# A change to a kernel

A Trainium2 kernel in raw Bass. Each change is traced through the code before it is run; then its result is given, and at the end why.

## The inputs

From the reference program:

~~~python
D_MODEL = 1024
BATCH = 1
SEQ = 256
DEPTH = 2
RMS_EPS = 1e-6
D_FF = 2816
SSD_WIDTH = D_MODEL
SSD_HEADDIM = 64
SSD_HEADS = SSD_WIDTH // SSD_HEADDIM
SSD_GROUPS = 2
SSD_HPG = SSD_HEADS // SSD_GROUPS
SSD_STATE = 128
SSD_CONV = 5
SSD_CHUNK = 128
SSD_XBC = SSD_WIDTH + 2 * SSD_GROUPS * SSD_STATE
MLA_HEADS = 8
MLA_Q_LORA = D_MODEL // 4
MLA_KV_LORA = D_MODEL // 8
MLA_NOPE = 64
MLA_ROPE = 32
MLA_QK = MLA_NOPE + MLA_ROPE
MLA_V = 64
MLA_WIDTH = MLA_HEADS * MLA_V
ROPE_BASE = 10000.0
ATTN_BLOCK = 128
CONV_WIDTH = D_MODEL // 2
CONV_GROUPS = 8
CONV_K = 3
D_MIX = SSD_WIDTH + MLA_WIDTH + CONV_WIDTH
IN_SIZES = (SSD_WIDTH, SSD_XBC, 2 * SSD_HEADS, MLA_Q_LORA, MLA_KV_LORA, MLA_ROPE, CONV_WIDTH, CONV_WIDTH, CONV_WIDTH)
D_IN = SSD_WIDTH + SSD_XBC + 2 * SSD_HEADS + MLA_Q_LORA + MLA_KV_LORA + MLA_ROPE + 3 * CONV_WIDTH
A_HEADS = 8
A_HEAD_DIM = 64
A_V_DIM = 2 * A_HEAD_DIM
A_WIDTH = A_HEADS * A_V_DIM
B_HEADS = 8
B_QK_DIM = 64
B_V_DIM = 128
CHUNK = 64
def setup_inputs(seed=0):
    out = dict(first_inputs(seed))
    for name, value in second_inputs(seed + 1).items():
        if name != "x":
            out[name + "_2"] = value
    return out
def setup_inputs(seed=0):
    import zlib
    import numpy as np
    out = dict(_drawn_inputs(seed))
    spreads = {}
    factors = {'mla_q_head_norm': 2.903,
     'norm_g_2': 7.29,
     'q_norm_g_2': 8.0,
     'k_norm_g_2': 8.0,
     'lambda_qk_2': 4.959,
     'attn_norm_g_2': 8.0,
     'conv_b_2': 31.373,
     'igate_b_2': 64.0,
     'mlstm_norm_g_2': 8.0}
    for name, (base, spread) in spreads.items():
        noise = np.random.default_rng([zlib.crc32(name.encode()), seed]).standard_normal(out[name].shape)
        drawn = base * np.exp(spread * noise) if base else spread * noise
        out[name] = __import__('jax').numpy.asarray(drawn.astype(out[name].dtype))
    for name, factor in factors.items():
        out[name] = (out[name] * factor).astype(out[name].dtype)
    return out
~~~

## The kernel

This version passes the check below. Parts that the changes do not touch are left out, as marked.

~~~python
from contextlib import ExitStack
import concourse.bass as bass
import numpy as np
from concourse import mybir
F32 = mybir.dt.float32
F32R = mybir.dt.float32r
I32 = mybir.dt.int32
ALU = mybir.AluOpType
ACT = mybir.ActivationFunctionType
AX = mybir.AxisListType
D = 1024
S = 256
FF = 2816
L = 2
EPS = 1e-6
# ... lines 16 to 32 left out
def offsets(items):
    at, out = 0, {}
# ... lines 35 to 39 left out
COL_AT, NCOL = offsets(COLS)
ROW_AT, NROW = offsets(ROWS)
# ... lines 42 to 70 left out
class Queues:
# ... lines 72 to 86 left out
    def _add(self, s, waits):
        todo = list(waits)
        while todo:
# ... lines 90 to 124 left out
class Program:
    def __init__(self, nc, ctx, io, stages, plan=None):
# ... lines 127 to 129 left out
        self.plan = [] if plan is None else plan
        self.taken = self.sent = self.split = 0
        self.raw_free = [None] * NRAW
        self.split_free = [None] * NSPLIT
        self.blocks = {}
        at = 0
        self.w_at = []
        for b in self.plan:
            self.w_at.append(at)
            at += 128 * b[3] * b[5]
        self.side, self.back = [], []
        self.pairs = [(0, 1), (2, 3), (4, 5)]
        self.tset = [6, 7]
        self.npair = self.ntr = self.stat_at = 0
        self.bank_free = [None] * 8
        self.nstage = 0
        self.allocate()
    def P(self, f, *w):
        return self.q.put("pe", f, *w)
    def V(self, f, *w):
        return self.q.put("dve", f, *w)
    def A(self, f, *w):
        return self.q.put("act", f, *w)
    def G(self, f, *w):
        return self.q.put("pool", f, *w)
# ... lines 155 to 161 left out
    def arena(self, name, shape, at, dt=F32, base=None):
# ... lines 163 to 165 left out
        off = (self.arena0 if base is None else base) + at
        assert off + n <= self.nc.sbuf_usable_end, (name, off + n - self.nc.sbuf_usable_end)
        return self.nc.alloc_sbuf_tensor_at(name, shape, dt, offset=off), at + (n + 31) // 32 * 32
    def allocate(self):
# ... lines 170 to 174 left out
        self.XTH = self.fixed("XTH", [128, 8, S], F32R)
        self.XTL = self.fixed("XTL", [128, 8, S], F32R)
# ... lines 177 to 190 left out
        self.EYE, self.LE, self.GE, self.LT, self.GT, self.BLK64, self.NEG, self.ONE = (
# ... lines 192 to 194 left out
        self.PS = [self.ctx.enter_context(self.nc.psum_tensor(f"bank{i}", [128, 512], F32)) for i in range(8)]
        mk = lambda n, s, a, dt=F32, base=None: self.arena(n, s, a, dt, base)
        self.FR, a = mk("FR", [128, 11264], 0, F32R)
        self.SG, a = mk("SG", [128, 2, 2, 512], a)
        self.H, a = mk("H", [128, 2, 2, 512], a)
        self.QTQ, _ = mk("QTQ", [96, 8, S], 0)
        self.QTK, _ = mk("QTK", [96, 8, S], 16384)
        m = 32768
        self.XBG, m = mk("XBG", [128, 2, 4, 260], m)
        self.XC, m = mk("XC", [128, 12, S], m)
        p1 = m
        self.SM, m = mk("SM", [128, 2, 448], m)
# ... lines 207 to 212 left out
        self.DA, m = mk("DA", [128, 2, 2, 128], m)
        self.DT, m = mk("DT", [128, 2, 32], m)
        self.SPT, m = mk("SPT", [128, 7, 64], m)
        self.EX, m = mk("EX", [128, 128], m)
        self.RBC, m = mk("RBC", [128, 2, S], m)
        self.LBH, m = mk("LBH", [128, 512], m, F32R)
        p4 = m
        self.CH, m = mk("CHC", [128, 4, S], m)
        self.PR, m = mk("PR", [128, 4, 258], m)
        self.CW, m = mk("CW", [128, 4, S], m)
# ... lines 223 to 252 left out
        self.BC, h = mk("BC", [128, 8, S], h)
# ... lines 254 to 265 left out
        self.RBC2, h = mk("RBC2", [128, 2, S], h)
        self.SQ, _ = mk("SQ", [128, 2, D], 0, base=self.xn_at)
    def col(self, name, l, i=0, n=1):
        at = COL_AT[name, l] + i
        return self.COL[:, at:at + n]
    def row(self, name, l, n):
        at = ROW_AT[name, l]
        return self.ROW[:, at:at + n]
# ... lines 274 to 279 left out
    def ahead(self):
# ... lines 281 to 283 left out
        while self.split < min(n, self.taken + NSPLIT):
            while self.sent < min(n, self.split + NRAW):
                j = self.sent
                _, _, _, nk, _, w = self.plan[j]
                at, size = self.w_at[j], nk * w
                src = self.io["WALL"][at:at + 128 * size].rearrange("(p n) -> p n", p=128)
                dst = self.RAW[:, j % NRAW, 0:size]
                self.blocks[j] = self.q.dma("sp", f"w{j % NRAW}", lambda e, d=dst, s=src: e.dma_start(d, s),
# ... lines 292 to 298 left out
            a = self.A(lambda e, hi=hi, raw=raw: e.activation(hi, raw, ACT.Copy), landed, self.split_free[j % NSPLIT])
            b = self.V(lambda e, hi=hi, lo=lo, raw=raw: e.tensor_tensor(lo, raw, hi.bitcast(F32), ALU.subtract),
# ... lines 301 to 309 left out
        self.ahead()
        nk, w = what[3], what[5]
        v = lambda t: t[:, j % NSPLIT, 0:nk * w].rearrange("p (k n) -> p k n", k=nk)
        return v(self.WH), v(self.WL), self.blocks.pop((j, "s"), None)
    def used(self, step):
        self.split_free[self.taken % NSPLIT] = step
        self.taken += 1
        self.ahead()
    def pair(self):
        self.npair += 1
        return self.pairs[self.npair % len(self.pairs)]
    def tbank(self):
        self.ntr += 1
        return self.tset[self.ntr % len(self.tset)]
    def free(self, banks, *steps):
        for x in (banks if isinstance(banks, (list, tuple)) else [banks]):
            self.bank_free[x] = list(steps)
    def run(self, gen):
        while True:
            try:
                next(gen)
                self.work()
            except StopIteration as e:
                return e.value
    def fill(self, n):
        while n and self.side:
            try:
                next(self.side[0])
                self.work()
                n -= 1
            except StopIteration:
                self.side.pop(0)
        if not self.side:
            self.work()
    def work(self):
        while self.back:
            try:
                return next(self.back[0])
            except StopIteration:
                self.back.pop(0)
    def settle(self):
        while self.back:
            self.work()
    def drain(self):
        while self.side:
            self.fill(1)
    def mm(self, out, lhs, rhs, start, stop, *w):
        return self.P(lambda e: e.matmul(out, lhs, rhs, start=start, stop=stop, skip_group_check=True), *w)
    def tr(self, out, in_, rows, *w):
        return self.P(lambda e: e.transpose(out, in_, self.EYE[0:rows, 0:rows]), *w)
    def lin(self, name, l, c0, w, xh, xl, ks, step, ready):
        b = self.pair()
        for k0 in ks[::step]:
            hi, lo, made = self.take(name, l, k0, step, c0, w)
            for kk in range(step):
                k = k0 + kk
                for t in range(2):
                    o = self.PS[b[t]][:, 0:w]
                    s = slice(128 * t, 128 * t + 128)
                    st = k == ks[0]
                    self.mm(o, xh[:, k, s], hi[:, kk, :], st, False, made, ready(k), self.bank_free[b[t]] if st else None)
                    self.mm(o, xl[:, k, s], hi[:, kk, :], False, False)
                    m = self.mm(o, xh[:, k, s], lo[:, kk, :], False, k == ks[-1])
            self.used(m)
            yield
        return b, m
    def lin_x(self, name, l, c0, w=512):
        return self.lin(name, l, c0, w, self.XTH, self.XTL, list(range(8)), 2, lambda k: self.xt[k])
    def lin_feat(self, name, l, c0):
        b = self.pair()
        for k0 in range(0, 8, 2):
            hi, lo, made = self.take(name, l, k0, 2, c0, 512)
            for kk in range(2):
                k = k0 + kk
                for c in range(4):
                    o = self.PS[b[c // 2]][:, 256 * (c % 2):256 * (c % 2) + 256]
                    f = slice(128 * c, 128 * c + 128)
                    st = k == 0 and c % 2 == 0
                    self.mm(o, hi[:, kk, f], self.XTH[:, k, :], st, False, made, self.xt[k],
                            self.bank_free[b[c // 2]] if st else None)
                    self.mm(o, hi[:, kk, f], self.XTL[:, k, :], False, False)
                    m = self.mm(o, lo[:, kk, f], self.XTH[:, k, :], False, k == 7)
            self.used(m)
            yield
        return b, m
    def power(self, out, in_, scale, bias, expo, *w):
        n = out.shape[1]
        a = self.V(lambda e: e.tensor_scalar(out, in_, scale, bias, ALU.mult, ALU.add), *w)
        return self.G(lambda e: e.tensor_tensor(out, out, self.HM[:, 0:n], ALU.pow), a)
    def split_T(self, bank, cols, hi, lo, scales, *w):
        n = len(scales)
        width = cols // n
        last = []
        for i, g in enumerate(scales):
            p = self.PS[bank][:, i * width:(i + 1) * width]
            h, x = hi[:, i * width:(i + 1) * width], lo[:, i * width:(i + 1) * width]
            if g is None:
                a = self.A(lambda e, h=h, p=p: e.activation(h, p, ACT.Copy), *w)
            else:
                a = self.A(lambda e, h=h, p=p, g=g: e.activation(h, p, ACT.Copy, scale=g), *w)
            last.append((a, h, x, p, g))
        end = []
        for i, (a, h, x, p, g) in enumerate(last):
            aw = last[-1][0]
            if g is None:
                end.append(self.V(lambda e, h=h, x=x, p=p: e.tensor_tensor(x, p, h.bitcast(F32), ALU.subtract), aw))
            else:
                end.append(self.V(lambda e, h=h, x=x, p=p, g=g: e.scalar_tensor_tensor(
                    x, p, g, h.bitcast(F32), ALU.mult, ALU.subtract), aw))
        self.free(bank, end[-1])
        return [last[-1][0], end[-1]]
    def to_T(self, src, nchunk, hi, lo, gains, ready):
        done = []
        for c in range(0, nchunk, 2):
            b = self.tbank()
            m = min(2, nchunk - c)
            for i in range(m):
                for t in range(2):
                    s = self.tr(self.PS[b][:, 256 * i + 128 * t:256 * i + 128 * t + 128],
                                src[:, t, 128 * (c + i):128 * (c + i) + 128], 128, ready[t], self.bank_free[b])
            h = hi[:, c:c + m, :].rearrange("p c s -> p (c s)")
            x = lo[:, c:c + m, :].rearrange("p c s -> p (c s)")
            done.append(self.split_T(b, 256 * m, h, x, gains[c:c + m], s))
        return [d for d in done for d in d]
    def new_x(self, n, ready):
# ... lines 435 to 442 left out
        at = 8 * self.nstage
        for c in range(4 * n, 4 * n + 4, 2):
            d = self.to_T2(c, [self.col(name, st[1], c), self.col(name, st[1], c + 1)], ready)
            self.xt[c] = self.xt[c + 1] = d
        for t in range(2):
            o = self.SS[:, at + 2 * t + n:at + 2 * t + n + 1]
            self.x_sq.append(self.A(lambda e, o=o, t=t, n=n: e.activation(
                self.JUNK[:, :], self.X[:, t, 512 * n:512 * n + 512], ACT.Square, accum_out=o), ready[t], self.x_sq[-1:]))
        if n == 1:
            r = self.SS[:, at + 4:at + 6]
            i = self.SS[:, at:at + 4].rearrange("p (t n) -> p t n", t=2)
            v = self.V(lambda e, r=r, i=i: e.tensor_tensor(r, i[:, :, 0], i[:, :, 1], ALU.add), self.x_sq)
            self.rstd = r
            self.rstd_ready = self.power(r, r, 1.0 / D, EPS, -0.5, v)
            self.x_sq = self.x_sq[-1:]
    def to_T2(self, c, gains, ready):
        b = self.tbank()
        for i in range(2):
            for t in range(2):
                s = self.tr(self.PS[b][:, 256 * i + 128 * t:256 * i + 128 * t + 128],
                            self.X[:, t, 128 * (c + i):128 * (c + i) + 128], 128, ready[t], self.bank_free[b])
# ... lines 464 to 466 left out
    def rstd_rows(self, dst):
        tb = self.tbank()
        v = []
        for t in range(2):
            v.append(self.V(lambda e, t=t, r=self.rstd: e.tensor_scalar(
                dst[:, 1, 128 * t:128 * t + 128], self.EYE, r[:, t:t + 1], None, ALU.mult), self.rstd_ready))
        for t in range(2):
            s = self.mm(self.PS[tb][:, 128 * t:128 * t + 128], self.ONE, dst[:, 1, 128 * t:128 * t + 128], t == 0, True,
                        v, self.bank_free[tb])
        a = self.A(lambda e: e.activation(dst[:, 0, :], self.PS[tb][:, 0:256], ACT.Copy), s)
        self.free(tb, a)
        return self.A(lambda e: e.activation(dst[:, 1, :], dst[:, 0, :], ACT.Square), a)
# ... lines 479 to 490 left out
    def ffn(self, l, which):
# ... lines 492 to 495 left out
        done = {}
# ... lines 497 to 529 left out
    def softplus(self, x, out, T, n, *w):
        c = [T[:, i, 0:n] for i in range(5)]
        m = self.V(lambda e: e.scalar_tensor_tensor(c[0], x, -1.0, x, ALU.mult, ALU.max), *w)
        e_ = self.A(lambda e: e.activation(c[1], c[0], ACT.Exp, scale=-1.0), m)
        yield
        v = self.V(lambda e: e.tensor_scalar(c[2], c[1], 2.0, None, ALU.add), e_)
        v = self.V(lambda e: e.reciprocal(c[2], c[2]), v)
        v = self.V(lambda e: e.tensor_tensor(c[3], c[1], c[2], ALU.mult), v)
        v = self.V(lambda e: e.tensor_tensor(c[2], c[3], c[3], ALU.mult), v)
        v = self.V(lambda e: e.tensor_scalar(c[4], c[2], 1.0 / 17, None, ALU.mult), v)
        yield
        for k in range(7, 0, -1):
            if k == 3:
                yield
            v = self.V(lambda e, k=k: e.scalar_tensor_tensor(c[4], c[4], 1.0 / (2 * k + 1), c[2], ALU.add, ALU.mult), v)
        v = self.V(lambda e: e.scalar_tensor_tensor(c[4], c[4], 1.0, c[3], ALU.add, ALU.mult), v)
        v = self.V(lambda e: e.tensor_scalar(c[0], x, 0.0, None, ALU.max), v)
        return self.V(lambda e: e.scalar_tensor_tensor(out, c[4], 2.0, c[0], ALU.mult, ALU.add), v)
    def rope_tables(self):
        s = self.sb_pos
        T = self.XN
# ... lines 551 to 565 left out
        for which, shift in ((0, np.pi / 2), (1, 0.0)):
            k = T[:, 0, 128:224]
            r = T[:, 0, 256:352]
            v = self.V(lambda e, s=shift: e.tensor_scalar(k, ang, 1 / two_pi, s / two_pi, ALU.mult, ALU.add), v)
            v = self.V(lambda e: e.tensor_scalar(k, k, 12582912.0, -12582912.0, ALU.add, ALU.add), v)
            v = self.V(lambda e: e.scalar_tensor_tensor(r, k, -parts[0], ang, ALU.mult, ALU.add), v)
            for c in parts[1:]:
                v = self.V(lambda e, c=c: e.scalar_tensor_tensor(r, k, -c, r, ALU.mult, ALU.add), v)
            yield
            v = self.V(lambda e, s=shift: e.tensor_scalar(r, r, float(s), HALF, ALU.add, ALU.min), v)
# ... lines 576 to 580 left out
    def setup(self):
# ... lines 582 to 600 left out
        self.back.append(self.rope_tables())
# ... lines 602 to 606 left out
    def head_norm(self, src, sq, n, width, *w):
        st = self.stat(n)
        a = self.A(lambda e: e.activation(sq, src, ACT.Square), *w)
        v = self.V(lambda e: e.tensor_reduce(st, sq.rearrange("p (n w) -> p n w", n=n), AX.X, ALU.add), a)
        return st, self.power(st, st, 1.0 / width, EPS, -0.5, v)
    def mix(self, l):
        q = self.q
# ... lines 614 to 621 stand in the diff
        b, m = self.run(self.lin_x("w_in", l, 2560, 448))
        sm = []
        for t in range(2):
# ... lines 625 to 630 stand in the diff
            b, m = yield from self.lin_feat("w_in", l, c0)
# ... lines 632 to 642 stand in the diff
                src = self.XBG[:, i, c, :]
                w = lambda tap, ch=ch: self.col("ssd_conv_w", l, 12 * tap + ch)
                v = self.V(lambda e, o=o, src=src, w=w, ch=ch: e.tensor_scalar(
                    o, src[:, 0:256], w(0), self.col("ssd_conv_b", l, ch), ALU.mult, ALU.add), ev)
                for tap in range(1, 5):
# ... lines 648 to 657 stand in the diff
            r2 = self.RBC[:, 1, :].unsqueeze(1).to_broadcast([128, 2, S])
            ch = []
            for h in range(2):
                v = self.V(lambda e, h=h, b=b: e.tensor_tensor(
                    self.CH[:, 2 * h:2 * h + 2, :], self.PS[b[h]][:, :].rearrange("p (c s) -> p c s", c=2), r2, ALU.mult), m, rbc)
                self.free(b[h], v)
                ch.append(v)
            b, m = yield from self.lin_feat("w_in", l, 4032)
            pr = []
            for h in range(2):
                v = self.V(lambda e, h=h, b=b: e.tensor_tensor(
                    self.PR[:, 2 * h:2 * h + 2, 1:257], self.PS[b[h]][:, :].rearrange("p (c s) -> p c s", c=2),
# ... lines 670 to 676 stand in the diff
                v = self.V(lambda e, o=o, c=c, w=w: e.tensor_scalar(o, self.PR[:, c, 0:256], w(0), None, ALU.mult), pr)
# ... lines 678 to 693 stand in the diff
                b, m = yield from self.lin_x("w_in", l, 512 * n)
                for t in range(2):
                    a = self.A(lambda e, t=t, n=n, b=b: e.activation(
                        self.ZS[:, t, 512 * n:512 * n + 512], self.PS[b[t]][:, :], ACT.Silu, scale=rs[:, t:t + 1]), m, rsr)
# ... lines 698 to 703 stand in the diff
            a1 = self.A(lambda e, t=t, s1=s1: e.activation(self.QK[:, t, 0:3, :].rearrange("p a b -> p (a b)")[:, 0:256],
                                                     self.SM[:, t, 32:288], ACT.Square, accum_out=s1), sm)
            a2 = self.A(lambda e, t=t, s2=s2: e.activation(self.QK[:, t, 3:5, :].rearrange("p a b -> p (a b)")[:, 0:128],
                                                     self.SM[:, t, 288:416], ACT.Square, accum_out=s2), sm)
            r1 = self.power(s1, s1, 1.0 / 256, EPS, -0.5, a1)
            r2 = self.power(s2, s2, 1.0 / 128, EPS, -0.5, a2)
# ... lines 710 to 716 stand in the diff
        lat = self.to_T(src, 3, lh, ll, [self.col("mla_q_norm", l, 0), self.col("mla_q_norm", l, 1),
                                         self.col("mla_kv_norm", l)], rq)
        self.fill(1)
        qk_w = []
        for c0, w in ((0, 512), (512, 256)):
            b, m = self.run(self.lin("mla_w_uq", l, c0, w, lh, ll, [0, 1], 2, lambda k: lat))
            for t in range(2):
                a = self.A(lambda e, t=t, b=b, c0=c0, w=w: e.activation(
                    self.QK[:, t, 0:8, :].rearrange("p a b -> p (a b)")[:, c0:c0 + w], self.PS[b[t]][:, 0:w], ACT.Copy), m)
# ... lines 726 to 728 left out
        for n in range(2):
            b, m = self.run(self.lin("mla_w_ukv", l, 512 * n, 512, lh2, ll2, [0], 1, lambda k: lat))
            for t in range(2):
                p = self.PS[b[t]][:, :].rearrange("p (h x) -> p h x", h=4)
                self.A(lambda e, t=t, n=n, p=p: e.activation(self.QK[:, t, 8 + 4 * n:12 + 4 * n, 0:64], p[:, :, 0:64], ACT.Copy), m)
                a = self.A(lambda e, t=t, n=n, p=p: e.activation(
                    self.MV[:, t, 256 * n:256 * n + 256].rearrange("p (h x) -> p h x", h=4), p[:, :, 64:128], ACT.Copy), m)
                self.free(b[t], a)
                qk_w.append(a)
        for t in range(2):
            qk_w.append(self.G(lambda e, t=t: e.tensor_copy(
                self.QK[:, t, 8:16, 64:96], self.SM[:, t, 416:448].unsqueeze(1).to_broadcast([128, 8, 32])), sm))
        qk_ready = []
        for t in range(2):
# ... lines 743 to 745 left out
            a = self.A(lambda e, flat=flat, sq=sq: e.activation(sq, flat, ACT.Square), qk_w, qk_ready)
            self.fill(1)
            v = self.V(lambda e, st=st, sq=sq: e.tensor_reduce(st, sq.rearrange("p (n w) -> p n w", n=16), AX.X, ALU.add), a)
            r = self.power(st, st, 1.0 / 96, EPS, -0.5, v)
            self.fill(1)
            v = self.V(lambda e, t=t, st=st: e.tensor_tensor(self.QK[:, t, :, :], self.QK[:, t, :, :],
                                                  st.unsqueeze(2).to_broadcast([128, 16, 96]), ALU.mult), r)
            for i, nm in ((0, "mla_q_head_norm"), (8, "mla_k_head_norm")):
                v = self.V(lambda e, t=t, i=i, nm=nm: e.tensor_tensor(
                    self.QK[:, t, i:i + 8, :], self.QK[:, t, i:i + 8, :],
                    self.row(nm, l, 96).unsqueeze(1).to_broadcast([128, 8, 96]), ALU.mult), v)
            self.fill(1)
            cos = self.ROPE[:, t, 0:16].unsqueeze(1).to_broadcast([128, 16, 16])
            sin = self.ROPE[:, t, 48:64].unsqueeze(1).to_broadcast([128, 16, 16])
            x1, x2 = self.QK[:, t, :, 64:80], self.QK[:, t, :, 80:96]
            v = self.rotate(x1, x2, cos, sin, [self.XN[:, t, 256 * i:256 * i + 256].rearrange("p (a b) -> p a b", a=16)
# ... lines 762 to 781 stand in the diff
                for t in range(2):
                    s = self.tr(self.PS[b][0:96, 256 * i + 128 * t:256 * i + 128 * t + 128],
                                self.QK[:, t, g + i, :], 128, qk_ready, self.bank_free[b])
            o = (self.QTQ, self.QTK)[g // 8][:, g % 8:g % 8 + 2, :]
            a = self.A(lambda e, o=o, b=b: e.activation(o.rearrange("p a s -> p (a s)"), self.PS[b][0:96, :], ACT.Copy), s)
            self.free(b, a)
            qt.append(a)
# ... lines 789 to 802 stand in the diff
            mx = self.stat(2)
            v = self.V(lambda e, b=b, mx=mx: e.tensor_reduce(
                mx, self.PS[b][:, :].rearrange("p (t k) -> p t k", t=2), AX.X, ALU.max), s)
            v = self.V(lambda e, mx=mx: e.tensor_scalar(mx, mx, -SC, None, ALU.mult), v)
            i = h % 2
            for t in range(2):
                a = self.A(lambda e, t=t, b=b, mx=mx, i=i, h=h: e.activation(
                    self.MP[:, i, t, :], self.PS[b][:, 256 * t:256 * t + 256], ACT.Exp, bias=mx[:, t:t + 1], scale=SC,
# ... lines 811 to 813 left out
        def flip(h):
            i = h % 2
            tb = self.tbank()
            for t in range(2):
                for kt in range(2):
                    s = self.tr(self.PS[tb][:, 256 * kt + 128 * t:256 * kt + 128 * t + 128],
                                self.MP[:, i, t, 128 * kt:128 * kt + 128], 128, state[h], self.bank_free[tb])
# ... lines 821 to 825 left out
        def values(h):
            i = h % 2
            for t in range(2):
                for kt in range(2):
                    s = self.mm(self.PS[2 + t][:, 64 * h:64 * h + 64], self.MPT[:, i, kt, 128 * t:128 * t + 128],
# ... lines 831 to 834 left out
        for h in range(10):
# ... lines 836 to 839 left out
            self.fill(1)
            if 1 <= h < 9:
                flip(h - 1)
            self.fill(1)
        r = self.V(lambda e: e.reciprocal(sums, sums), state.get("x"), q.last("act"))
        mo = []
        for t in range(2):
            v = self.V(lambda e, t=t: e.tensor_tensor(
                self.MO[:, t, :].rearrange("p (h x) -> p h x", h=8), self.PS[2 + t][:, :].rearrange("p (h x) -> p h x", h=8),
                sums[:, 8 * t:8 * t + 8].unsqueeze(2).to_broadcast([128, 8, 64]), ALU.mult), r, s)
            self.free(2 + t, v)
            st, r2 = self.head_norm(self.MO[:, t, :], self.XN[:, 0, 512 * t:512 * t + 512], 8, 64, v)
            self.fill(1)
            v = self.V(lambda e, t=t, st=st: e.tensor_tensor(
# ... lines 854 to 886 stand in the diff
        for dst, src, i in ((self.RB[64:128, :], self.io["SELC"][0], 1), (self.LBH[0:64, :], self.io["LBC"][0], 2)):
            rbz.append(q.dma("pool", f"s{i}", lambda e, dst=dst, src=src: e.dma_start(dst, src), last))
        tb = self.tbank()
        for t in range(2):
            for d in range(2):
                s = self.mm(self.PS[tb][:, 256 * t + 128 * d:256 * t + 128 * d + 128], self.DA[:, t, d, :],
                            (self.LE, self.GE)[d], t == 0 and d == 0, True, self.bank_free[tb], da)
        ps = self.PS[tb]
        a1 = self.A(lambda e: e.activation(self.LBH[64:128, :], ps[64:128, :], ACT.Copy), s, rbz)
        a2 = self.A(lambda e: e.activation(self.RB[0:64, 0:512], ps[0:64, :], ACT.Copy), s)
        v1 = self.V(lambda e: e.tensor_tensor(self.AC[32:64, :], ps[32:64, :], self.RB[32:64, 0:512].bitcast(F32), ALU.subtract), a2)
        v0 = self.V(lambda e: e.tensor_copy(self.AC[0:32, :], self.RB[0:32, 0:512].bitcast(F32)), v1)
        v2 = self.V(lambda e: e.tensor_tensor(self.LBH[96:128, :], ps[96:128, :], self.LBH[96:128, :].bitcast(F32), ALU.subtract), a1, v0)
        self.free(tb, v2)
        ac, lb = [v0, v1], [a1, v2]
        tb = self.tbank()
        for t in range(2):
            for d in range(2):
                at = 64 * t + 32 * d
                s = self.mm(self.PS[tb][:, at:at + 16], (self.LE, self.GE)[d], self.DA[:, t, d, 0:16],
                            t == 0 and d == 0, True, self.bank_free[tb])
                s = self.mm(self.PS[tb][:, at + 16:at + 32], (self.GT, self.LT)[d], self.DA[:, t, d, 0:16], False, True)
        ex = self.A(lambda e, tb=tb: e.activation(self.EX[:, :], self.PS[tb][:, 0:128], ACT.Exp), s)
        self.free(tb, ex)
        xs_ready = [[], []]
        for t in range(2):
            for c in range(0, 8, 4):
                tb = self.tbank()
                for i in range(4):
                    s = self.tr(self.PS[tb][:, 128 * i:128 * i + 128], self.XC[:, c + i, 128 * t:128 * t + 128], 128,
                                self.xc, self.bank_free[tb])
                a = self.A(lambda e, t=t, c=c, tb=tb: e.activation(self.XS[:, t, 128 * c:128 * c + 512], self.PS[tb][:, :], ACT.Copy), s)
                self.free(tb, a)
                xs_ready[t].append(a)
        tb = self.tbank()
        for t in range(2):
            for g in range(2):
                s = self.tr(self.PS[tb][:, 256 * t + 128 * g:256 * t + 128 * g + 128],
                            self.XC[:, 8 + g, 128 * t:128 * t + 128], 128, self.xc, self.bank_free[tb])
        btk = self.A(lambda e, tb=tb: e.activation(self.BTK[:, :, :].rearrange("p t n -> p (t n)"), self.PS[tb][:, :], ACT.Copy), s)
        self.free(tb, btk)
        tb = self.tbank()
        for t in range(2):
            for g in range(2):
                ts = slice(128 * t, 128 * t + 128)
                s = self.mm(self.PS[tb][:, 256 * t + 128 * g:256 * t + 128 * g + 128], self.XC[:, 8 + g, ts],
                            self.XC[:, 10 + g, ts], t == 0 and g == 0, True, self.bank_free[tb])
        cb = []
        for d, msk in ((0, self.LE), (1, self.GE)):
            cb.append(self.V(lambda e, d=d, msk=msk, tb=tb: e.tensor_tensor(
                self.CBM[:, d, :, :, :].rearrange("p t g s -> p (t g) s"), self.PS[tb][:, :].rearrange("p (a s) -> p a s", a=4),
                msk.unsqueeze(1).to_broadcast([128, 4, 128]), ALU.mult), s))
        self.free(tb, cb[-1])
        out_pair = {}
        def wout(n):
            ks = [12, 13, 14, 15, 8, 9, 10, 11] + list(range(8))
            b = self.pair()
            for k0 in ks[::2]:
                hi, lo, made = self.take("w_out", l, k0, 2, 512 * n, 512)
                for k in (k0, k0 + 1):
                    for t in range(2):
                        o = self.PS[b[t]][:, :]
                        s = slice(128 * t, 128 * t + 128)
                        self.mm(o, mh[:, k, s], hi[:, k - k0, :], k == 12, False, made, y_done[k],
                                self.bank_free[b[t]] if k == 12 else None)
                        self.mm(o, ml[:, k, s], hi[:, k - k0, :], False, False)
                        m = self.mm(o, mh[:, k, s], lo[:, k - k0, :], False, k == 7)
# ... lines 954 to 959 stand in the diff
            return self.G(lambda e: e.tensor_tensor(
                self.XD[:, d, :].rearrange("p (h x) -> p h x", h=16), self.XS[:, t, :].rearrange("p (h x) -> p h x", h=16),
                self.DT[:, t, 16 * d:16 * d + 16].unsqueeze(2).to_broadcast([128, 16, 64]), ALU.mult), *w)
        rb_step = {}
        rb_read = [None] * 4
        def seg_rows(n):
            k, hq = n // 4, n % 4
            rb_step[n] = self.G(lambda e: e.tensor_tensor(
                self.RB[0:64, 512 * hq:512 * hq + 512].rearrange("p (h s) -> p h s", h=4),
                self.SEL[0:64, 512 * hq:512 * hq + 512].rearrange("p (h s) -> p h s", h=4),
                self.AC[0:64, 128 * k:128 * k + 128].unsqueeze(1).to_broadcast([64, 4, 128]), ALU.mult),
# ... lines 971 to 976 left out
        for d, t in ((1, 1), (0, 0)):
            x_ = xd(t, d, xs_ready)
            at = 64 * t + 32 * d + 16
            g_ = self.G(lambda e, d=d, at=at: e.tensor_tensor(
                self.XDD[:, :].rearrange("p (h x) -> p h x", h=16), self.XD[:, d, :].rearrange("p (h x) -> p h x", h=16),
                self.EX[:, at:at + 16].unsqueeze(2).to_broadcast([128, 16, 64]), ALU.mult), x_, ex, prev)
            for g in range(2):
                b = 2 + g
                s = self.mm(self.PS[b][:, :], self.BTK[:, t, 128 * g:128 * g + 128], self.XDD[:, 512 * g:512 * g + 512],
                            True, True, g_, btk, self.bank_free[b])
                prev = s
                a = self.A(lambda e, d=d, g=g, b=b: e.activation(self.STT[:, d, 512 * g:512 * g + 512], self.PS[b][:, :], ACT.Copy), s)
# ... lines 989 to 998 left out
        def seg(n):
            k, hq = n // 4, n % 4
            t, d, i, b = k // 2, k % 2, n % 4, 2 + n % 2
            s = self.mm(self.PS[b][:, :], self.LBH[:, 128 * k:128 * k + 128], self.RB[:, 512 * hq:512 * hq + 512],
                        True, True, rb_step[n], lb, rbz, self.bank_free[b])
# ... lines 1004 to 1007 left out
            if n % 2:
                v = self.A(lambda e, e_=e_, b=b: e.activation(e_, self.PS[b][:, :], ACT.Relu, scale=-1.0), s, et_free[i])
# ... lines 1010 to 1014 left out
            a = self.A(lambda e, e_=e_, sg=sg: e.activation(e_, e_, ACT.Exp, scale=sg), v)
            g = hq // 2
            made[n] = self.V(lambda e, e_=e_, d=d, t=t, g=g: e.tensor_tensor(
                e_.rearrange("p (h s) -> p h s", h=4), e_.rearrange("p (h s) -> p h s", h=4),
                self.CBM[:, d, t, g, :].unsqueeze(1).to_broadcast([128, 4, 128]), ALU.mult), a, cb)
        def apply(n):
# ... lines 1021 to 1024 left out
            for hh in range(4):
                h = 4 * hq + hh
                s = self.mm(self.PS[g][:, 64 * (h % 8):64 * (h % 8) + 64], e_[:, 128 * hh:128 * hh + 128],
# ... lines 1028 to 1032 left out
        def finish(t):
            nonlocal yt_free
            d = 1 - t
            at = 64 * t + 32 * d
# ... lines 1037 to 1078 left out
        self.tset = [6, 7]
# ... lines 1080 to 1083 left out
        self.pairs = [(0, 1), (2, 3)]
        self.add_x(lambda n: w0 if n == 0 else wout(1), 1.0)
        self.pairs = [(0, 1), (2, 3), (4, 5)]
# ... lines 1087 to 1094 left out
    def flip_x(self, src, c0, c1, hi, lo, gains, ready, *w):
        done = []
# ... lines 1097 to 1107 left out
    def hyb(self, l):
# ... lines 1109 to 1114 left out
        for dst, src, i in ((self.RB2[64:128, :], self.io["SELC"][1], 1), (self.LBM[0:64, :], self.io["LBC"][1][:, 0:256], 2)):
# ... lines 1116 to 1120 left out
        self.pairs = [(4, 5), (6, 7)]
        self.tset = [3]
# ... lines 1123 to 1132 left out
        rbc = self.rstd_rows(self.RBC2)
# ... lines 1134 to 1146 left out
        def bqk(g, c0):
            b, m = yield from self.lin_feat("w_in_2", l, c0)
            rb = self.RBC2[:, 0, :].unsqueeze(1).to_broadcast([128, 2, S])
            ev = []
# ... lines 1151 to 1157 left out
        def conv(g, ev):
            for c in range(4 * g, 4 * g + 4):
                w = lambda tap, c=c: self.col("conv_w_2", l, 8 * tap + c)
                v = self.V(lambda e, c=c, w=w: e.tensor_scalar(self.BC[:, c, :], self.BX[:, c, 0:256], w(0),
                                                               self.col("conv_b_2", l, c), ALU.mult, ALU.add), ev)
                for tap in (1, 2, 3):
                    v = self.V(lambda e, c=c, w=w, tap=tap: e.scalar_tensor_tensor(
                        self.BC[:, c, :], self.BX[:, c, tap:tap + 256], w(tap), self.BC[:, c, :], ALU.mult, ALU.add), v)
                cv.append(v)
                yield
            if g == 1:
                for i in range(2):
                    o = self.BC[:, 4 * i:4 * i + 4, :]
                    bc.append(self.A(lambda e, o=o: e.activation(o, o, ACT.Silu), cv))
        cv = []
        def chain():
# ... lines 1174 to 1208 left out
            rb = []
# ... lines 1210 to 1225 left out
        ev = [[], []]
# ... lines 1227 to 1239 left out
        def qk_post(j):
            nm = ("q_norm_g_2", "k_norm_g_2")[j]
            rd = []
            for t in range(2):
                src = qh[j][:, t, :]
# ... lines 1245 to 1362 left out
        self.side = [qk_lin(0), qk_lin(1), gate(2048, self.VA, ACT.Copy, va, got), bos(),
                     gate(8208, self.GA, ACT.Sigmoid, ga, heads_done), gate(3072, self.AZ, ACT.Silu, az, qd[1]), bz(),
                     gate(9232, self.GB, ACT.Sigmoid, gb, heads_done), wb()]
# ... lines 1366 to 1371 left out
        def num(h, i, v):
            for t in range(2):
                o = self.PS[2][:, 130 * t:130 * t + 129]
                for st in range(t + 1):
                    at = 128 * t if st == 0 else 256
# ... lines 1377 to 1384 left out
        for h in range(8):
            i = 2 * (h % 2)
            lo_, c = 64 * (h % 2), h // 2
            for st in range(2):
                at, t0, w = (0, 0, 256) if st == 0 else (256, 128, 128)
                s2 = self.mm(self.PS[1][:, at:at + w], self.LBM[:, 128 * st:128 * st + 128],
                             self.RB2[:, 256 * h + t0:256 * h + t0 + w], st == 0, st == 1, seg_ready, ld, self.bank_free[1])
            for st in range(2):
                at, t0, w = (0, 0, 256) if st == 0 else (256, 128, 128)
# ... lines 1394 to 1454 left out
        for h in range(8):
# ... lines 1456 to 1465 left out
            sm = self.stat(4)
# ... lines 1467 to 1472 left out
            for r in range(2):
                for t, c0, c1 in ((0, 0, 128), (1, 128, 384)):
                    a1 = self.A(lambda e, r=r, t=t, c0=c0, c1=c1, i=i, mx=mx, sm=sm: e.activation(
                        self.PA[:, i, r, c0:c1], self.PS[r][:, c0:c1], ACT.Exp, bias=mx[:, 3 * r + t:3 * r + t + 1],
                        scale=0.125, accum_out=sm[:, 2 * t + r:2 * t + r + 1]), v, pf)
# ... lines 1478 to 1513 left out
        self.drain()
        self.settle()
        self.tset = [0, 1, 2, 3]
# ... lines 1517 to 1535 left out
        self.pairs = [(0, 1), (2, 3), (4, 5)]
        self.tset = [6, 7]
# ... lines 1538 to 1555 left out
def dram(nc, arrays):
    io = {n: nc.dram_tensor(f"in_{n}_dram", a.shape, mybir.dt.from_np(a.dtype), kind="ExternalInput").ap()
          for n, a in arrays.items()}
    io["out"] = nc.dram_tensor("out_0_dram", (1, S, D), F32, kind="ExternalOutput").ap()
# ... lines 1560 to 1599 left out
~~~

## The check

Each version is built for the chip and then run in the instruction-level simulator with its race detector on. The run must end, and the outputs must be finite and agree with the reference within bounds. A version can fail by a data race, a semaphore race, a deadlock, NaN or inf, wrong values, a read of memory that it has not written, or a refusal by the build. The simulator fills memory that was never written with NaN and refuses most reads of bytes that still belong to an earlier tile. The race detector takes semaphore waits and drains, with what follows from them, as order. Queue order serves between TensorE's matmuls and transposes, except in the row-tile case below; on another engine it does not order a compute instruction's write after an earlier compute instruction's read, whatever the distance. It also counts as data races, when nothing orders them, two engines on one PSUM bank and 32-partition quadrant, reads included; two matmuls from different row tiles of one tiling mode into one bank and quadrant; and two Pool instructions in which different Q7 cores both read or both write the same 16 partitions, the cores being counted from each operand's start partition. A wait on an engine's compute instruction covers its earlier compute instructions. Most reads of SBUF or PSUM bytes last written under another tensor's name are refused, padding included.

## Change 1, to the kernel above

~~~diff
--- before.py
+++ after.py
@@ -614,8 +614,8 @@
         self.settle()
         xt_last = self.barrier()
         rs, rsr = self.rstd, self.rstd_ready
-        rbc = self.rstd_rows(self.RBC)
-        self.pairs = [(4, 5), (2, 3)]
+        self.pairs = [(4, 5), (6, 7)]
+        self.tset = [0, 1]
         pads = [self.V(lambda e, i=i: e.memset(self.XBG[:, i, :, :], 0.0)) for i in range(2)]
         pads.append(self.V(lambda e: e.memset(self.DA[:, :, :, :], 0.0)))
         pads.append(self.V(lambda e: e.memset(self.PR[:, :, :], 0.0)))
@@ -625,6 +625,7 @@
             sm.append(self.A(lambda e, t=t, b=b: e.activation(self.SM[:, t, :], self.PS[b[t]][:, 0:448], ACT.Copy,
                                                               scale=rs[:, t:t + 1]), m, rsr))
             self.free(b[t], sm[t])
+        rbc = self.rstd_rows(self.RBC)
         conv_free = [None, None]
         self.xc = []
         def xbc(g, c0):
@@ -632,11 +633,17 @@
             i = g % 2
             ev = []
             rb = self.RBC[:, 0, :].unsqueeze(1).to_broadcast([128, 2, S])
+            while g == 2 and not conved:
+                self.work()
             for h in range(2):
                 ev.append(self.V(lambda e, h=h, b=b: e.tensor_tensor(
                     self.XBG[:, i, 2 * h:2 * h + 2, 2:258],
                     self.PS[b[h]][:, :].rearrange("p (c s) -> p c s", c=2), rb, ALU.mult), m, conv_free[i], pads, rbc))
                 self.free(b[h], ev[h])
+            self.back.append(conv(g, ev))
+        conved = []
+        def conv(g, ev):
+            i = g % 2
             for c in range(4):
                 ch = 4 * g + c
                 o = self.XC[:, ch, :]
@@ -648,10 +655,12 @@
                     v = self.V(lambda e, o=o, src=src, w=w, tap=tap: e.scalar_tensor_tensor(
                         o, src[:, tap:tap + 256], w(tap), o, ALU.mult, ALU.add), v)
                 conv_free[i] = v
-                if c < 3:
-                    yield
-            o = self.XC[:, 4 * g:4 * g + 4, :]
-            self.xc.append(self.A(lambda e, o=o: e.activation(o, o, ACT.Silu), v))
+                yield
+            conved.append(v)
+            if g == 2:
+                for i in range(3):
+                    o = self.XC[:, 4 * i:4 * i + 4, :]
+                    self.xc.append(self.A(lambda e, o=o: e.activation(o, o, ACT.Silu), conved))
         yc = []
         def gated():
             b, m = yield from self.lin_feat("w_in", l, 3008)
@@ -670,7 +679,18 @@
                     self.CH[:, 2 * h:2 * h + 2, :], ALU.mult), m, ch, pads)
                 self.free(b[h], v)
                 pr.append(v)
-            cv = []
+            self.back.append(conv2(pr))
+            b, m = yield from self.lin_feat("w_in", l, 3520)
+            while not cv:
+                self.work()
+            for h in range(2):
+                w_ = self.CW[:, 2 * h:2 * h + 2, :].rearrange("p c s -> p (c s)")
+                y = self.V(lambda e, h=h, b=b, w_=w_: e.tensor_tensor(w_, self.PS[b[h]][:, :], w_, ALU.mult), m, cv)
+                self.free(b[h], y)
+                yc.append(y)
+            self.back.append(conv_norm())
+        cv = []
+        def conv2(pr):
             for c in range(4):
                 w = lambda tap, c=c: self.col("conv_w", l, 4 * tap + c)
                 o = self.CW[:, c, :]
@@ -678,16 +698,38 @@
                 for tap in (1, 2):
                     v = self.V(lambda e, o=o, c=c, w=w, tap=tap: e.scalar_tensor_tensor(
                         o, self.PR[:, c, tap:tap + 256], w(tap), o, ALU.mult, ALU.add), v)
-                if c % 2:
-                    yield
+                yield
             rb = self.RBC[:, 0, :].unsqueeze(1).to_broadcast([128, 4, S])
-            v = self.G(lambda e: e.tensor_tensor(self.CW[:, :, :], self.CW[:, :, :], rb, ALU.mult), v)
-            b, m = yield from self.lin_feat("w_in", l, 3520)
+            cv.append(self.G(lambda e: e.tensor_tensor(self.CW[:, :, :], self.CW[:, :, :], rb, ALU.mult), v))
+        def conv_norm():
+            sqc = self.A(lambda e: e.activation(self.CH[:, :, :], self.CW[:, :, :], ACT.Square), yc)
+            cr = []
+            yield
             for h in range(2):
+                tb = self.tbank()
+                s = self.mm(self.PS[tb][:, :], self.BLK64, self.CH[:, 2 * h:2 * h + 2, :].rearrange("p c s -> p (c s)"),
+                            True, True, sqc, self.bank_free[tb])
+                o = self.PR[:, :, :].rearrange("p c s -> p (c s)")[:, 512 * h:512 * h + 512]
+                a = self.A(lambda e, o=o, tb=tb: e.activation(o, self.PS[tb][:, :], ACT.Copy, scale=1.0 / 64, bias=EPS), s, yc)
+                self.free(tb, a)
+                a = self.A(lambda e, o=o: e.activation(o, o, ACT.Sqrt), a)
+                yield
+                v = self.V(lambda e, o=o: e.reciprocal(o, o), a)
                 w_ = self.CW[:, 2 * h:2 * h + 2, :].rearrange("p c s -> p (c s)")
-                y = self.V(lambda e, h=h, b=b, w_=w_: e.tensor_tensor(w_, self.PS[b[h]][:, :], w_, ALU.mult), m, v)
-                self.free(b[h], y)
-                yc.append(y)
+                v = self.V(lambda e, o=o, w_=w_: e.tensor_tensor(w_, w_, o, ALU.mult), v)
+                cr.append(v)
+                yield
+            for c in range(4):
+                g = self.col("conv_out_norm", l, c)
+                a = self.A(lambda e, c=c, g=g: e.activation(mh[:, 12 + c, :], self.CW[:, c, :], ACT.Copy, scale=g), cr)
+                v = self.V(lambda e, c=c, g=g: e.scalar_tensor_tensor(
+                    ml[:, 12 + c, :], self.CW[:, c, :], g, mh[:, 12 + c, :].bitcast(F32), ALU.mult, ALU.subtract), a)
+                y_done[12 + c] = [a, v]
+                yield
+        mh = self.FR[:, 0:4096].rearrange("p (c s) -> p c s", s=S)
+        ml = self.FR[:, 4096:8192].rearrange("p (c s) -> p c s", s=S)
+        y_done = {}
+        qt = []
         zs = [[], []]
         def z():
             for n in range(2):
@@ -698,6 +740,21 @@
                     self.free(b[t], a)
                     zs[t].append(a)
         self.side = [xbc(0, 1024), xbc(1, 1536), xbc(2, 2048), gated(), z()]
+        da = []
+        def decay():
+            v = self.V(lambda e: e.tensor_tensor(
+                self.SPT[:, 6, :].rearrange("p (t n) -> p t n", t=2), self.SM[:, :, 0:32],
+                self.row("ssd_dt_bias", l, 32).unsqueeze(1).to_broadcast([128, 2, 32]), ALU.add), sm)
+            dt = yield from self.softplus(self.SPT[:, 6, :], self.DT[:, :, :].rearrange("p t n -> p (t n)"), self.SPT, 64, v)
+            ea = self.A(lambda e: e.activation(self.SPT[:, 5, 0:32], self.row("ssd_a_log", l, 32), ACT.Exp))
+            for d in range(2):
+                src = self.DT[:, :, 16 * d:16 * d + 16]
+                a_ = self.SPT[:, 5, 16 * d:16 * d + 16].unsqueeze(1).to_broadcast([128, 2, 16])
+                v = self.V(lambda e, d=d, src=src, a_=a_: e.tensor_tensor(self.DA[:, :, d, 64:80], src, a_, ALU.mult), dt, ea, pads)
+                for at, sgn in ((96, 1.0), (0, -1.0), (32, -1.0)):
+                    da.append(self.V(lambda e, d=d, at=at, sgn=sgn: e.tensor_scalar(
+                        self.DA[:, :, d, at:at + 16], self.DA[:, :, d, 64:80], sgn, None, ALU.mult), v))
+        self.back.append(decay())
         rq = []
         for t in range(2):
             s1, s2 = self.stat(1), self.stat(1)
@@ -710,7 +767,7 @@
             v1 = self.V(lambda e, t=t, s1=s1: e.tensor_scalar(self.MP[:, t, 0, :], self.SM[:, t, 32:288], s1, None, ALU.mult), r1)
             v2 = self.V(lambda e, t=t, s2=s2: e.tensor_scalar(self.MP[:, t, 1, 0:128], self.SM[:, t, 288:416], s2, None, ALU.mult), r2)
             rq.append([v1, v2])
-        self.fill(4)
+        self.fill(3)
         lh = self.FR[:, 0:768].rearrange("p (c s) -> p c s", s=S)
         ll = self.FR[:, 768:1536].rearrange("p (c s) -> p c s", s=S)
         src = self.MP[:, :, :, :].rearrange("p t a s -> p t (a s)")
@@ -762,20 +819,7 @@
                                                for i in range(4)], v)
             self.fill(1)
             qk_ready.append(v)
-        v = self.V(lambda e: e.tensor_tensor(
-            self.SPT[:, 6, :].rearrange("p (t n) -> p t n", t=2), self.SM[:, :, 0:32],
-            self.row("ssd_dt_bias", l, 32).unsqueeze(1).to_broadcast([128, 2, 32]), ALU.add), sm)
-        dt = self.run(self.softplus(self.SPT[:, 6, :], self.DT[:, :, :].rearrange("p t n -> p (t n)"), self.SPT, 64, v))
-        ea = self.A(lambda e: e.activation(self.SPT[:, 5, 0:32], self.row("ssd_a_log", l, 32), ACT.Exp))
-        da = []
-        for d in range(2):
-            src = self.DT[:, :, 16 * d:16 * d + 16]
-            a_ = self.SPT[:, 5, 16 * d:16 * d + 16].unsqueeze(1).to_broadcast([128, 2, 16])
-            v = self.V(lambda e, d=d, src=src, a_=a_: e.tensor_tensor(self.DA[:, :, d, 64:80], src, a_, ALU.mult), dt, ea, pads)
-            for at, sgn in ((96, 1.0), (0, -1.0), (32, -1.0)):
-                da.append(self.V(lambda e, d=d, at=at, sgn=sgn: e.tensor_scalar(
-                    self.DA[:, :, d, at:at + 16], self.DA[:, :, d, 64:80], sgn, None, ALU.mult), v))
-        qt = []
+        self.fill(2)
         for g in range(0, 16, 2):
             b = self.tbank()
             for i in range(2):
@@ -789,14 +833,14 @@
             if g % 4:
                 self.fill(1)
         SC = 96 ** -0.5
-        self.pairs = [(4, 5)]
+        self.tset = [1]
         pt_free = [None, None]
         mp_free = [None, None]
         sums = self.stat(16)
         obw = [self.bank_free[2], self.bank_free[3]]
         state = {}
         def scores(h):
-            b = h % 2
+            b = 0
             for t in range(2):
                 s = self.mm(self.PS[b][:, 256 * t:256 * t + 256], self.QTQ[:, h, 128 * t:128 * t + 128],
                             self.QTK[:, h, :], t == 0, t == 1, qt, self.bank_free[b])
@@ -854,33 +898,11 @@
                 self.MO[:, t, :].rearrange("p (h x) -> p h x", h=8), self.MO[:, t, :].rearrange("p (h x) -> p h x", h=8),
                 st.unsqueeze(2).to_broadcast([128, 8, 64]), ALU.mult), r2)
             mo.append(v)
-        mh = self.FR[:, 0:4096].rearrange("p (c s) -> p c s", s=S)
-        ml = self.FR[:, 4096:8192].rearrange("p (c s) -> p c s", s=S)
-        y_done = {}
         d_ = self.to_T(self.MO, 4, mh[:, 8:12, :], ml[:, 8:12, :], [self.col("mla_out_norm", l, c) for c in range(4)], mo)
         for c in range(8, 12):
             y_done[c] = d_
-        self.drain()
-        sqc = self.A(lambda e: e.activation(self.CH[:, :, :], self.CW[:, :, :], ACT.Square), yc)
-        cr = []
-        for h in range(2):
-            tb = self.tbank()
-            s = self.mm(self.PS[tb][:, :], self.BLK64, self.CH[:, 2 * h:2 * h + 2, :].rearrange("p c s -> p (c s)"),
-                        True, True, sqc, self.bank_free[tb])
-            o = self.PR[:, :, :].rearrange("p c s -> p (c s)")[:, 512 * h:512 * h + 512]
-            a = self.A(lambda e, o=o, tb=tb: e.activation(o, self.PS[tb][:, :], ACT.Copy, scale=1.0 / 64, bias=EPS), s, yc)
-            self.free(tb, a)
-            a = self.A(lambda e, o=o: e.activation(o, o, ACT.Sqrt), a)
-            v = self.V(lambda e, o=o: e.reciprocal(o, o), a)
-            w_ = self.CW[:, 2 * h:2 * h + 2, :].rearrange("p c s -> p (c s)")
-            v = self.V(lambda e, o=o, w_=w_: e.tensor_tensor(w_, w_, o, ALU.mult), v)
-            cr.append(v)
-        for c in range(4):
-            g = self.col("conv_out_norm", l, c)
-            a = self.A(lambda e, c=c, g=g: e.activation(mh[:, 12 + c, :], self.CW[:, c, :], ACT.Copy, scale=g), cr)
-            v = self.V(lambda e, c=c, g=g: e.scalar_tensor_tensor(
-                ml[:, 12 + c, :], self.CW[:, c, :], g, mh[:, 12 + c, :].bitcast(F32), ALU.mult, ALU.subtract), a)
-            y_done[12 + c] = [a, v]
+        while len(yc) < 2 or len(self.side) > 1 or self.back:
+            self.fill(1)
         last = self.barrier()
         ld = [q.dma("act", "s0", lambda e: e.dma_start(self.SEL[:, :], self.io["SELC"][0]), last)]
         rbz = []
@@ -954,6 +976,8 @@
                 self.used(m)
                 yield
             return b, m
+        self.drain()
+        self.settle()
         self.pairs = [(4, 5)]
         w0 = wout(0)
         def xd(t, d, *w):
~~~

### Trace

1. Hunks in order.
- 614: `rstd_rows(self.RBC)` moves below the `SM` evacuation. Pairs become (4,5),(6,7) and `tset` becomes [0,1].
- 632: `xbc` ends after evacuating into `XBG`. The taps move to `conv`, appended to `self.back`; the Silu on `XC` runs once, at g == 2.
- 670-698: `gated` hands its taps to `conv2` and its norm to `conv_norm` (`CW`, `CH`, `PR`, `FR` columns 12-15 of `mh`/`ml`).
- 740: `decay` goes onto `self.back` (`SPT`, `DT`, `DA`).
- 767: `fill(4)` becomes `fill(3)`.
- 820: the inline softplus goes and `fill(2)` enters.
- 833: `tset=[1]`, and scores use bank 0 only.
- 898: the inline norm goes, replaced by a loop of `fill(1)`.
- 976: `drain` moves before `w0`, followed by a new `settle`.

2. `rstd_rows` at its new place. `tbank()` gives 0 or 1; its matmuls wait on `bank_free[tb]`, and `self.free(tb, a)` follows without a yield. `RBC` is written before `xbc` reads it, and the evacuation waits on `rbc`. This closes.

3. `FR` columns of `conv_norm`. `mh[:, 12:16]` is elements 3072-4095, bytes 12288-16383. `ml[:, 12:16]` is elements 7168-8191, bytes 28672-32767. `QTQ` covers 0-8191 and `QTK` 16384-24575; `lh`/`ll` end at 6144; `mh`/`ml` columns 8-11 cover 8192-12287 and 24576-28671. The early writes meet none of these. Closed by the offsets.

4. `conv_norm` scratch. The `CH` Square waits on `yc`, VectorE steps later than the `pr` reads of `CH` and the `conv2` reads of `PR`; a wait on a step covers the engine's earlier ones. The `PR` writes wait on `s, yc`. `EPS` bias, Sqrt and reciprocal are carried over from the removed block. This closes.

5. Does a generator hold a matmul pair while main code takes the same pair? `pair()` only increments `npair` and alternates two entries; it consults nothing. Protection comes from `bank_free`, which is refreshed only when the evacuation is emitted and calls `free`.

Let the `SM` run take npair = X. The first step of `xbc(0)` takes X+1. The four main runs, two of `mla_w_uq` and two of `mla_w_ukv`, take the next numbers unless a side generator starts between them.

6. Side steps before those runs. `lin_feat` loops k0 = 0, 2, 4, 6 with a `yield` at the end of every trip, the last included. Its return, and so the evacuation in `xbc`, needs a fifth `next`.

Before the change: `fill(4)` covers the four trips and the `fill(1)` after `lat` is the fifth. That emits the evacuation, calls `self.free(b[h], ev[h])`, and yields at c = 0. The pair is released before the runs.

After the change: `fill(3)` covers k0 = 0, 2, 4, and `fill(1)` covers k0 = 6. Four steps in all; the generator stands at the last yield. All matmuls are issued and no evacuation is emitted.

7. Can anything emit it before the runs? `run` calls `next(gen)` and `self.work()`, and `work` advances only `self.back`, which holds `decay`. Lines 726 to 728 are left out; they stand after the uq activation, and `lh2` and `ll2`, used next, have no printed definition. Main code has no printed `fill` from `qk_w = []` until the one after the Square over `qk_w`.

8. Pairs by number. `xbc(0)`: X+1. uq c0=0: X+2, the other pair. uq c0=512: X+3, the same parity as X+1. ukv n=0: X+4. ukv n=1: X+5, the same parity again. With two pairs, X+1, X+3 and X+5 are one pair, say (4,5).

In uq c0=512, k == 0 gives `st` True, and the wait is `self.bank_free[b[t]]`, still the step from before `xbc(0)`. That start writes columns 0:256 of both banks over the unread `xbc(0)` sums. ukv n=1 then writes all 512 columns. The Trainium skill's PSUM page says a flagged first matmul clears the bits and overwrites, with no error. The raw convolution input is lost.

9. What does the detector see? After ukv n=1, ACT reads bank `b[t]` twice per t (`QK` columns, then `MV`). Then `fill(1)` resumes `xbc(0)`, whose VectorE evacuation reads `self.PS[b[h]]` and waits on `m, conv_free[i], pads, rbc`. `m` is the `xbc` matmul issued before all four runs; `conv_free[0]` is None; `pads` and `rbc` are older still. None covers the ukv matmuls or the ACT evacuations.

10. Could VectorE be ordered indirectly? `used(m)` calls `ahead()`, which may put an ACT copy and a VectorE subtract on the queues, the copy waiting on `split_free`. That could order VectorE after the ukv matmuls. It is emitted inside the run, before the ukv ACT evacuations in ACT's queue, so a wait on it does not cover them. `decay` offers nothing either: its four advances match the four earlier fills, and its waits on `ea` fall before uq. No printed VectorE wait follows the ukv `a` steps before the `xbc` evacuation; the `tensor_reduce` waiting on the Square is issued after `fill(1)`.

So VectorE and ACT read the same bank and all its quadrants with no order between them. The PSUM page names ScalarE read against VectorE read on one bank and quadrant as a collision, and the check counts reads.

11. Remaining places. `decay` waits on `sm`, `pads`, `ea`; `self.drain()`/`self.settle()` before `w0` finish the rest. `tset=[1]` stays through the transposes of `XS` and `BTK`, all atomic with `free`; its effect in the omitted part of `finish` is not visible. `scores` on bank 0 waits on `bank_free[0]`. `obw` for banks 2 and 3 is older than before and safe.

12. Weighing. The lost pair follows from the generator's yield count and the parity of `pair()`, on every schedule. It yields an unordered VectorE/ACT access to one PSUM bank, and also wrong convolution values. The race would be reported when the accesses run, ahead of the output comparison. The forecast is a data race, with wrong values as the runner-up should some omitted wait order the two reads.

Verdict before the run: it fails with a data race (chance of passing: 6 in 100).

### Result

The version failed with a data race.

~~~text
PsumBankConflict: PSUM bank conflict (core 0): DVE READ(bank4) and the earlier Activation READ(bank4) both use PSUM bank 4, partitions 0-31, and nothing orders them: the earlier instruction is Activation instruction #173 and engine DVE is only synchronized with Activation instructions through #171.
Prior Instruction I-15483 : ACT Activation out=[dt.float32@MV_71_set+256:[[1024, 128], [1, 256]]] in=[dt.float32@bank4_set+64:[[512, 128], [128, 4], [1, 64]], 0, 1, 0] func=ActivationFunctionType.Copy  update:S[done_act]++1
Current Instruction I-11289 : DVE TensorTensor wait:S[done_pe]>=100 out=[dt.float32@XBG_68_set+2:[[2080, 128], [260, 2], [1, 256]]] in=[dt.float32@bank4_set:[[512, 128], [1, 512]], dt.float32@RBC_79_set:[[512, 128], [0, 2], [1, 256]]] op=AluOpType.mult  update:S[done_dve]++1
~~~

## Trying a fix

Steps 5 to 9 of the trace found this fault: bank4, the DVE read into XBG that waits only for done_pe 100, and the Activation read #173 into MV, with DVE synchronized only through #171. The four main runs need a pair that no suspended side generator holds; (2, 3) is idle until obw is taken. `tset=[1]` outlives attention into the code where apply accumulates in PS[g].

~~~diff
--- before.py
+++ after.py
@@ -776,4 +776,5 @@
         self.fill(1)
         qk_w = []
+        self.pairs = [(2, 3)]
         for c0, w in ((0, 512), (512, 256)):
             b, m = self.run(self.lin("mla_w_uq", l, c0, w, lh, ll, [0, 1], 2, lambda k: lat))
@@ -796,4 +797,5 @@
             qk_w.append(self.G(lambda e, t=t: e.tensor_copy(
                 self.QK[:, t, 8:16, 64:96], self.SM[:, t, 416:448].unsqueeze(1).to_broadcast([128, 8, 32])), sm))
+        self.pairs = [(4, 5), (6, 7)]
         qk_ready = []
         for t in range(2):
@@ -979,4 +981,5 @@
         self.drain()
         self.settle()
+        self.tset = [6, 7]
         self.pairs = [(4, 5)]
         w0 = wout(0)
~~~

The uq and ukv runs no longer touch the banks that hold the xbc(0) sums, and obw is read after their last evacuations. Side generators keep (4, 5) and (6, 7); the order of take calls is unchanged. Restoring tset after the drain returns the earlier transpose banks once z has left them. What remains is a second fault hidden by the first, most likely in left-out lines around apply and finish or where a step crosses the barrier. Chance of passing: 77 in 100.

The patched version passed the check.

The pass confirms that with `(2, 3)` for the four main runs the parked `xbc(0)` sums stay intact; this cures the fault, though the patched version was not run on a chip. Consecutive main runs lose their alternation, each start waiting for the last evacuation. The `tset` line guesses at left-out parts of `finish` and was not tested alone. The second fault that the try named as remaining did not show in the run. `pair()` still checks no holder, so any later interleaved run needs the same care.

## Why change 1 failed

By the check and the Trainium skill's PSUM page, two engines on one bank and quadrant need order, reads included. Before the change, the fifth `next`, made by the `fill(1)` after `lat`, emitted the `XBG` evacuation and its `self.free` before any main run could take that pair. A chip is harmed too: the flagged matmuls overwrite the unread sums, and colliding reads return wrong data.

The trace in hindsight. The real cause was reached, and steps 6 to 9 decided it. The yield counts and the byte ranges in step 3 hold on a recount.

Step 12 left open whether an omitted wait orders the two reads; the message settles that none does. Step 7 rested in part on lines 726 to 728, left out; the result bears out that no evacuation was emitted there. Its statement that `self.back` holds `decay` during the four runs is false: `decay` has three yields, so the fourth advance, in the `fill(1)` after `lat`, ends it and `self.back` is empty. The conclusion stands, since `work` then advances nothing. Step 11's remarks on `finish` and `obw` also rest on left-out lines. The overwritten convolution sums that the trace named as runner-up are absent from the patched version, whose main runs use banks that no side generator takes.

To carry over. When a change alters how many steps a generator is advanced before other code draws from a rotating set of PSUM banks, count its yields up to the evacuation, and check that no bank is handed out again between its first matmul and the step that records its release.
